# A change to a kernel

A Trainium2 kernel in raw Bass. Each change is traced through the code before it is run; then its result is given, and at the end why.

## The inputs

From the reference program:

~~~python
D_MODEL = 1024
BATCH = 1
SEQ = 256
DEPTH = 2
N_A_LAYERS = DEPTH // 2
N_B_LAYERS = DEPTH - N_A_LAYERS
D_FF = 4 * D_MODEL
NORM_EPS = 1e-6
NEG = -1e30
DIFF_HEAD_DIM = 64
DIFF_HEADS = D_MODEL // (2 * DIFF_HEAD_DIM)
Q_BLOCK = 128
REL_BUCKETS = 32
REL_MAX_DIST = 128
REL_HEADS = 2 * DIFF_HEADS
NSA_HEAD_DIM = 64
NSA_HEADS = D_MODEL // NSA_HEAD_DIM
NSA_KV_HEADS = 4
NSA_GROUP = NSA_HEADS // NSA_KV_HEADS
CMP_LEN = 32
CMP_STRIDE = 16
CMP_HIDDEN = 256
SLC_LEN = 64
SLC_TOPK = 16
SLC_FORCED_LOCAL = 2
FORCE_BONUS = 1e4
WINDOW = 512
NSA_Q_BLOCK = 32
NSA_IN_COLS = NSA_HEADS * NSA_HEAD_DIM + 3 * NSA_HEADS
KV_COLS = 6 * NSA_KV_HEADS * NSA_HEAD_DIM
N_MIXERS = 2
MLA_HEADS = 8
MLA_Q_RANK = 384
MLA_KV_RANK = 256
MLA_NOPE_DIM = 128
MLA_ROPE_DIM = 64
MLA_V_DIM = 128
ROPE_THETA = 10000.0
MOBA_HEADS = 8
MOBA_HEAD_DIM = D_MODEL // MOBA_HEADS
MOBA_BLOCK = 256
MOBA_TOP_K = 3
REL_MAX_DISTANCE = 1024
D_FF_2 = 4 * D_MODEL
RMS_EPS = 1e-6
N_MOBA_LAYERS = DEPTH // 2
def setup_inputs(seed=0):
    out = dict(first_inputs(seed))
    for name, value in second_inputs(seed + 1).items():
        if name != "x":
            out[name + "_2"] = value
    return out
def setup_inputs(seed=0):
    import zlib
    import numpy as np
    out = dict(_drawn_inputs(seed))
    spreads = {}
    factors = {'attn_norm': 4.466,
     'a_subln': 5.865,
     'kv_ada_b': 5.941,
     'kv_norm': 8.0,
     'cmp_pos': 4.32,
     'mla_q_a_norm_2': 8.0,
     'mla_q_nope_norm_2': 8.0,
     'mla_q_rope_norm_2': 8.0,
     'mla_k_nope_norm_2': 8.0,
     'mla_k_rope_norm_2': 8.0,
     'moba_q_norm_2': 8.0,
     'moba_k_norm_2': 8.0}
    for name, (base, spread) in spreads.items():
        noise = np.random.default_rng([zlib.crc32(name.encode()), seed]).standard_normal(out[name].shape)
        drawn = base * np.exp(spread * noise) if base else spread * noise
        out[name] = __import__('jax').numpy.asarray(drawn.astype(out[name].dtype))
    for name, factor in factors.items():
        out[name] = (out[name] * factor).astype(out[name].dtype)
    return out
~~~

## The kernel

This version passes the check below. Parts that the changes do not touch are left out, as marked.

~~~python
from contextlib import ExitStack
import math
import numpy as np
import concourse.bass as bass
from concourse import mybir
F32 = mybir.dt.float32
F32R = mybir.dt.float32r
I32 = mybir.dt.int32
F16 = mybir.dt.float16
BF16 = mybir.dt.bfloat16
ALU = mybir.AluOpType
ACT = mybir.ActivationFunctionType
AX = mybir.AxisListType.X
P = 128
D = 1024
T = 256
TT = T // P
KT = D // P
FF = 4 * D
W = 512
SLOTS = 10
PIECES = 5
PIECE = 1024
# ... lines 24 to 32 left out
BANKS = 4
TWO_PI = 2.0 * math.pi
# ... lines 35 to 41 stand in the diff
def slot_piece(s):
    return 4 + 2 * s + (2 if s > 4 else 0)
PARAM_ROWS = [("c", 8), ("ada_b0", 48), ("ada_b1", 48), ("kv_b", 16),
# ... lines 45 to 47 left out
def param_columns():
    col, at = {}, 0
    for name, n in PARAM_ROWS:
        col[name] = at
        at += n
    return col, at
def pow2_split(value, bits, parts):
    out = []
    for _ in range(parts - 1):
        e = math.floor(math.log2(abs(value))) if value else 0
        q = 2.0 ** (e - bits + 1)
        head = math.floor(value / q) * q
# ... lines 60 to 62 left out
def weight_plan():
    plan = []
    def feat(kt, lo, hi):
        return [((0, kt), (n, n + P)) for n in range(lo, hi, P)]
    def tok(kt, lo, hi):
        step = max(1, min(kt, PIECE // (hi - lo)))
# ... lines 69 to 76 left out
    def ada(layer, cs):
        return [((f"ada{layer}", c), (f"ada{layer}", 0, c * W), KT, W, tok(KT, 0, W)) for c in cs]
# ... lines 79 to 90 left out
    def ada_part(c, k):
        return (("ada0", c), ("ada0", 0, c * W), KT, W, [((k, k + 2), (0, W))])
    def a_v(c):
        return mat("a_in", D, 3 * D, "tttttt")[4 + c][1:3] + (W, tok(KT, 0, W))
    def a_qk(h):
        return [(("a_qk", h), ("a_in", 0, h * P), KT, P, [((0, KT), (0, P)), ((0, KT), (D, D + P))])]
    def a_v_part(c, j):
        name, kt, w, parts = a_v(c)
# ... lines 99 to 113 stand in the diff
    plan += mix(mlp("m0"), ada(0, range(10, 12)) + ada("kv", range(4)) + ada(1, range(6)))
    w_kv, b_in = mat("w_kv", D, 1536, ["f", "ft", "ft"]), mat("b_in", D, 1072, "fft")
    cmp = [(("cmp_w1", s), ("cmp_w1", s, 0), 16, 256, tok(16, 0, 256)[j:j + 1]) for j in range(4) for s in range(2)]
    q_rest = b_in[1]
    plan += ada(1, range(6, 8)) + w_kv[:2] + cmp + w_kv[2:] + b_in[:1] + b_in[2:]
    plan += [q_rest[:4] + (q_rest[4][:2],), (("b_in_end", 1),) + q_rest[1:4] + (q_rest[4][2:],)]
# ... lines 120 to 138 left out
def build(nc, dram, out):
    col, n_cols = param_columns()
    plan = weight_plan()
    chunk_of = {c[0]: c for c in plan}
    loads = [(c[0], ks, ns) for c in plan for ks, ns in c[4]]
    first_load, load_of = {}, {}
    for i, (key, ks, ns) in enumerate(loads):
        first_load.setdefault(key, i)
        load_of[key, ks[0], ns[0]] = i
# ... lines 148 to 150 left out
    for i, (key, _, _) in enumerate(pieces):
        first_piece.setdefault(key, i)
    with ExitStack() as ctx:
        def sb(name, shape, dt=F32):
            return ctx.enter_context(nc.sbuf_tensor(name, shape, dt))
        sems = {}
        def sem(name):
            if name not in sems:
                sems[name] = ctx.enter_context(nc.semaphore(name))
            return sems[name]
# ... lines 161 to 166 left out
        def in_turn(name, elements, others):
            with nc.sbuf_tensor(name, [P, elements], F32) as first:
# ... lines 169 to 181 left out
        xn = sb("xn", [P, TT, D])
# ... lines 183 to 186 left out
        ex = sb("ex", [P, ATT, STRIP])
        pt = att[:, 2 * STRIP:].rearrange("p (b c) -> p b c", c=STRIP)
        tmp = att[:, 0:2 * W].rearrange("p (b c) -> p b c", c=W)
        acc = sb("acc", [P, 3, W])
        early_sums = [ex[:, :, :].rearrange("p a c -> p (a c)")[:, i * W:(i + 1) * W] for i in range(3)] + [att[:, 0:W]]
        params = sb("params", [P, n_cols])
        mod = sb("mod", [P, 112])
        gs = sb("gs", [P, KT])
        gs2 = sb("gs2", [P, KT])
        c_col = sb("c_col", [P, KT])
# ... lines 197 to 199 left out
        ones = sb("ones", [P, 1])
        mhalf = sb("mhalf", [P, 32])
        mask = sb("mask", [P, STRIP])
        stat = sb("stat", [P, 32])
# ... lines 204 to 216 left out
        lazy_gain = {"l": gl, **{name: params[:, col[p]:col[p] + KT] for name, p in
# ... lines 218 to 220 left out
        o_lo = arena_r[:, 2048:4096].rearrange("p (j t) -> p j t", t=T)
        blocks = arena[:, 4096:6144].rearrange("p (s l g n) -> p s l g n", s=2, l=16, n=16)
# ... lines 223 to 229 stand in the diff
        p_cmp = extra[:, 0:1024].rearrange("p (t g c) -> p t g c", t=TT, c=P)
        pt_cmp = extra[:, 1024:2048].rearrange("p (g t) -> p g t", t=T)
# ... lines 232 to 279 left out
        bank = ctx.enter_context(nc.psum_tensor("bank", [P, BANKS, W], F32))
# ... lines 281 to 286 left out
        filled = [sem(f"filled{i}") for i in range(BANKS)]
        drained = [sem(f"drained{i}") for i in range(BANKS)]
        matvec_done = sem("matvec_done")
        mod_drained = sem("mod_drained")
# ... lines 291 to 297 left out
        freed = {}
        def loaded(i):
            (k0, k1), (n0, n1) = loads[i][1:]
            return wring[:, i % SLOTS, 0:(k1 - k0) * (n1 - n0)].rearrange("p (k n) -> p k n", n=n1 - n0)
        def load_wait(eng, i):
            eng.wait_ge(load_in[i % SLOTS], 16 * (i // SLOTS + 1))
        NORMS = ["a0", "m0", "kv", "m1", "l", "m2", "o", "m3"]
        uses = {}
        piece_of = {}
        n_uses = [0]
        owed = [0] * BANKS
        def bank_take(pe, key, readers=1):
            b = n_uses[0] % BANKS
            if owed[b]:
                pe.wait_ge(drained[b], owed[b])
            owed[b] += readers
            uses[key] = (b, n_uses[0] // BANKS + 1, owed[b])
            piece_of[key] = len(read_end) - 1
            n_uses[0] += 1
            return b
# ... lines 318 to 324 left out
        def keep_ahead(who, p, n=PIECES):
            while p >= 0 and next_split[who] < min(p + n, len(pieces)):
                split[who](next_split[who])
                next_split[who] += 1
        def bank_full(eng, key):
            if eng.engine in (mybir.EngineType.Activation, mybir.EngineType.DVE):
                keep_ahead("act" if eng.engine == mybir.EngineType.Activation else "dve", piece_of[key])
            b, n, _ = uses[key]
            eng.wait_ge(filled[b], n)
            return bank[:, b, :]
        def bank_emptied(eng, key):
            b, _, n = uses[key]
# ... lines 337 to 348 stand in the diff
        def matvec_index(key):
            return matvec_order.index(key)
        block = ctx.enter_context(nc.Block())
        @block.tensor
        def _(pe):
            def mod_columns(key):
                i = matvec_index(key)
                b = bank_take(pe, ("mod", key))
                pe.wait_ge(matvec_done, i + 1)
# ... lines 358 to 371 stand in the diff
                    key = (name, "turn", 2 * t + half)
                    b = bank_take(pe, key)
                    piece_of[key] = -1
                    for i in range(min(4, tiles - 4 * half)):
                        j = 4 * half + i
                        last = nc.tensor.transpose(bank[:, b, i * P:(i + 1) * P], src[:, t, j * P:(j + 1) * P],
                                                   ident[:, :])
                    last.then_inc(filled[b], 1)
            def keep_warm(n, to=None):
                if to is None:
                    b = n_uses[0] % BANKS
                    if owed[b]:
                        pe.wait_ge(drained[b], owed[b])
# ... lines 385 to 387 left out
            def turn_normed(name, t, outs=1):
                if t == 0:
                    keep_warm(10)
                pe.wait_ge(sem("normed"), TT * NORMS.index(name) + t + 1)
# ... lines 392 to 400 left out
            def turn_both(name, outs=1):
                for t in range(TT):
                    keep_warm(10)
                    pe.wait_ge(sem("normed"), TT * NORMS.index(name) + t + 1)
# ... lines 405 to 407 left out
            def turned(name, t, outs=1):
                pe.wait_ge(sem(f"{name}_split"), 2 * (t + 1) * outs)
# ... lines 410 to 441 left out
            def by_token(key, src, kt, readers=1, first_k=0, between=None, apart=False, step=None):
# ... lines 443 to 445 left out
                def part(t, p):
                    wh, wl = piece_view(whi, p), piece_view(wlo, p)
                    k0, k1 = pieces[p][1]
# ... lines 449 to 480 left out
            def gate_rows(name, first):
                pe.wait_ge(mod_drained, drained_by(first // 4, first // 4 + 1))
                for g in range(2):
                    b = bank_take(pe, (name, "gate", g))
                    for j in range(4):
                        c = first + 4 * g + j
                        last = nc.tensor.matmul(bank[:, b, j * P:(j + 1) * P], mod[:, c:c + 1].to_broadcast([P, P]),
                                                ident[:, :], start=True, stop=True)
                    last.then_inc(filled[b], 1)
            def attention(name, units, q_parts, pairs, v, dv, beside=None):
# ... lines 491 to 515 left out
                def mix(v_):
# ... lines 517 to 522 left out
                    nc.tensor.matmul(bank[:, b, dv:2 * dv], p_[:, 2 * P:3 * P], vv[:, 1, :], start=False,
                                     stop=True).then_inc(filled[b], 1)
# ... lines 525 to 543 left out
            def out_product(name, key):
# ... lines 545 to 550 left out
                def second():
                    if name == "diff":
                        pe.wait_ge(sem("diff_o_ready"), 2)
                    turn(f"{name}_o", 1, o_tok)
                    turned(f"{name}_o", 1)
                by_token((key, 0), (h_hi, h_lo), KT, between=second)
                by_token((key, 1), (h_hi, h_lo), KT, apart=True)
# ... lines 558 to 564 stand in the diff
                    if k % 2 == 0:
                        load_wait(pe, load)
                    r = 32 * (k % 4)
                    last = nc.tensor.matmul(bank[r:r + 32, b, :], c_pad[:, k, :], loaded(load)[:, k % 2, :],
                                            start=(k < 4), stop=(k >= 4), skip_group_check=True)
                    if k % 2:
                        freed[load] = (sem("late_half"), i + 1) if k < 4 else (filled[b], uses["late_rows", i][1])
                    if k == 3:
                        last.then_inc(sem("late_half"), 1)
                if k1 == KT:
                    last.then_inc(filled[b], 1)
# ... lines 576 to 581 stand in the diff
                last.then_inc(filled[b], 1)
            def lookup(s):
                b = bank_take(pe, ("bias2", s))
# ... lines 585 to 589 left out
                last.then_inc(filled[b], 1)
            def mlp(tag, ada=(), before_last=None, beside=None, inside=None):
                ada = list(ada)
# ... lines 593 to 641 left out
            def ada_rows(i):
                key = ("ada0", opening[i])
                for k in range(KT):
                    load = load_of[key, k - k % 2, 0]
                    if k % 2 == 0:
                        load_wait(pe, load)
# ... lines 648 to 653 left out
                for k in range(0, KT, 2):
                    freed[load_of[key, k, 0]] = (sem("early_half" if k < 4 else "early_rows"), i + 1)
# ... lines 656 to 666 left out
            for t in range(TT):
                pe.wait_ge(sem("normed"), t + 1)
                turn("a0", t)
# ... lines 670 to 672 left out
            ada_rows(3)
# ... lines 674 to 680 stand in the diff
                p = piece_wait()
                wh, wl = piece_view(whi, p), piece_view(wlo, p)
                k0, k1 = pieces[p][1]
                for t in range(TT):
                    for k in range(k0, k1):
# ... lines 686 to 688 left out
                    if end:
                        piece_of[key + ("tok", t)] = p - 3
                        if t == 0:
                            last.then_inc(filled[banks[0]], 1)
# ... lines 693 to 720 left out
            def diff_mix(u):
# ... lines 722 to 732 left out
                nc.tensor.matmul(o[:, P:T], p_[:, 2 * P:3 * P], v_[:, 1, :], start=False, stop=True).then_inc(
                    filled[uses["diff_o", u][0]] if u < 6 else sem("diff_mixed"), 1)
            def diff_back(u):
# ... lines 736 to 743 left out
                                               ident[:, :])
# ... lines 745 to 750 stand in the diff
                if head is None:
# ... lines 752 to 754 left out
                else:
                    b = bank_take(pe, ("a_qk", head))
# ... lines 757 to 761 left out
                if head is None:
                    for j in range(2):
                        token_piece(("a_v", 1), banks, h, j == 1)
                else:
                    qk_piece(head, b, 1)
                if slot_head(s - 3) is not None:
                    diff_back(slot_head(s - 3))
                if slot_head(s - 2) is not None:
# ... lines 770 to 779 stand in the diff
            diff_turns(6)
# ... lines 781 to 795 left out
            for c in range(2):
# ... lines 797 to 809 stand in the diff
            by_feature(("w_kv", 1), h_kv, T, name="k_slc")
            by_token(("w_kv", 1), h_kv, KT)
            q_banks = []
            def q_part(j, i):
                if j % 2 == 0 and i == 0:
                    q_banks.append(bank_take(pe, ("q", j // 2)))
# ... lines 816 to 908 left out
            def cmp_hidden():
                first = {s: [i for i, l in enumerate(loads) if l[0] == ("cmp_w1", s)] for s in range(2)}
# ... lines 911 to 928 left out
            def cmp_turned():
# ... lines 930 to 933 left out
                last.then_inc(filled[b], 1)
            def cmp_keys():
# ... lines 936 to 943 left out
                last.then_inc(filled[b], 1)
# ... lines 945 to 951 left out
                last.then_inc(filled[b], 1)
# ... lines 953 to 962 left out
            def between(b, i):
# ... lines 964 to 970 stand in the diff
            for b in range(18):
# ... lines 972 to 976 left out
                    nsa_turns(b - 1, 0)
# ... lines 978 to 984 stand in the diff
                    nsa_mix(b - 2)
# ... lines 986 to 1003 left out
            def turn_second(name, count):
                def step(t, k):
# ... lines 1006 to 1008 left out
                    pe.wait_ge(sem("x_split"), 16 * LAZY.index(name) + KT * t + k + 1)
                return step
            def out_end(key, src, banks, name):
                for t in range(TT):
                    for c in range(2):
# ... lines 1014 to 1016 left out
                        k0, k1 = pieces[p][1]
# ... lines 1018 to 1077 left out
            def in_piece(j):
# ... lines 1079 to 1082 left out
                k0, k1 = pieces[p][1]
# ... lines 1084 to 1093 left out
            def latent_turn(what):
                first, n = (0, 3) if what == "q" else (3, 2)
# ... lines 1096 to 1179 left out
            for u in range(4, 8):
                c, k0 = divmod(u - 4, 2)
# ... lines 1182 to 1239 left out
            for u in range(4, 8):
                c, k0 = divmod(u - 4, 2)
# ... lines 1242 to 1263 left out
        rstd_at = {}
        @block.vector
        def _(dve):
# ... lines 1267 to 1286 left out
            def matvec(key, k0=0, k1=KT):
                i = matvec_index(key)
                a = acc[:, i % 3, :]
                for k in range(k0, k1):
                    load = load_of[key, k - k % 2, 0]
                    w = loaded(load)[:, k % 2, :]
                    if k % 2 == 0:
                        load_wait(dve, load)
                    settle()
                    if k == 0:
                        ins = v.tensor_scalar(a, w, c_col[:, 0:1], None, ALU.mult)
                    else:
                        ins = v.scalar_tensor_tensor(a, w, c_col[:, k:k + 1], a, ALU.mult, ALU.add)
                    if k < KT - 1:
                        link(ins)
                        if k % 2:
                            freed[load] = (done, n_done[0])
                if k1 == KT:
                    ins.then_inc(matvec_done, 1)
                    freed[load] = (matvec_done, i + 1)
            def mod_drain(key):
                i = ada_index(key)
                name, c = key
                first = col[{"ada0": "ada_b0", "ada1": "ada_b1", "adakv": "kv_b"}[name]]
                src = bank_full(dve, ("mod", key))
                v.tensor_tensor(mod[:, 4 * i:4 * i + 4], src[:, 0:4], params[:, first + 4 * c:first + 4 * c + 4],
# ... lines 1313 to 1325 stand in the diff
                if tag:
                    rstd_at[tag] = k
# ... lines 1328 to 1330 left out
            def gain(dst, name, scale_col):
                dve.wait_ge(mod_drained, drained_by(*range(scale_col // 4 - 2, scale_col // 4 + 2)))
# ... lines 1333 to 1336 left out
            def split_turned(name, t, outs, tiles=KT):
                for g in (2 * t, 2 * t + 1):
                    n = min(4, tiles - 4 * (g % 2))
                    for o, (hi, lo, gn, sh) in enumerate(outs):
                        f = whole(g, o)[:, 0:n, :]
                        part = tile_part(g, n)
                        if g % 2 == 0:
# ... lines 1344 to 1353 left out
                            if o == len(outs) - 1:
                                ins[-1].then_inc(drained[uses[(name, "turn", g)][0]], 1)
# ... lines 1356 to 1442 left out
            def square_root_free(name):
                dve.wait_ge(sem("x_squared"), 2 * list(x_sums).index(name) + 2)
                sums = x_sums[name]
# ... lines 1446 to 1454 left out
            def last_of(key):
                return first_piece[key] + 3
# ... lines 1457 to 1460 left out
            def mlp(tag, ada=(), other=None, last=None):
                ada = list(ada)
                base = first_piece[(f"{tag}_w1", 0)]
                late = None
# ... lines 1465 to 1470 left out
                for j in range(64):
                    p = base + j
                    if late is not None:
                        g_low(late)
                        late = None
                    key = pieces[p][0]
                    local = p - first_piece[key]
                    if key[0].endswith("w1") and local % 2:
                        late = 2 * key[1] + local // 2
# ... lines 1480 to 1516 left out
            def gate(name):
                for g in range(2):
                    src = bank_full(dve, (name, "gate", g))
                    v.tensor_copy(gate_row[:, g * W:(g + 1) * W], src).then_inc(drained[uses[(name, "gate", g)][0]], 1)
# ... lines 1521 to 1597 left out
            v.tensor_copy(c_pad[:, :, 0], c_col[:, :]).then_inc(sem("c_ready"), 1)
            for t in range(TT):
                at = rstd(1, D, ("a0", t))
                rstd_wait()
                v.tensor_scalar(xn[:, t, :], x_res[:, t, :], rs[:, at:at + 1], None, ALU.mult).then_inc(sem("normed"), 1)
# ... lines 1603 to 1608 left out
            def opening_drain(i):
                c = opening[i]
                first = col["ada_b0"] + 4 * c
                dve.wait_ge(sem("early_columns"), i + 1)
                v.tensor_tensor(mod[:, 4 * c:4 * c + 4], early_banks[i][:, 0:4], params[:, first:first + 4],
                                ALU.add).then_inc(mod_drained, 1)
            opening_drain(0)
            opening_drain(1)
            dve.wait_ge(mod_drained, 2)
            link(v.tensor_scalar(gs[:, :], mod[:, 8:16], 1.0, None, ALU.add))
            settle()
            v.tensor_tensor(gs[:, :], gs[:, :], params[:, col["an0"]:col["an0"] + KT], ALU.mult).then_inc(
# ... lines 1621 to 1623 left out
            dve.wait_ge(mod_drained, 3)
            outs = [(h_hi, h_lo, gs, mod[:, 0:8])]
            for t in range(TT):
# ... lines 1627 to 1634 stand in the diff
            link(v.tensor_scalar(lam[:, 3:4], lam[:, 2:3], LAM_INIT, None, ALU.subtract))
# ... lines 1636 to 1658 left out
            def diff_even(u):
# ... lines 1660 to 1669 left out
                ins.then_inc(drained[uses["diff_o", u][0]] if u < 6 else sem("diff_evened"), 1)
            def diff_low(u):
# ... lines 1672 to 1680 stand in the diff
                p = slot_piece(s)
# ... lines 1682 to 1684 left out
                if slot_head(s - 3) is not None:
# ... lines 1686 to 1695 stand in the diff
                if slot_head(s - 3) is not None:
# ... lines 1697 to 1707 stand in the diff
            diff_combine(7)
# ... lines 1709 to 1721 left out
            norm("m0", [(h_hi, h_lo, gs, mod[:, 24:32])], 2,
                 lambda t: residual(("a_out", 1, "tok", t), t, 1, True), first_piece[("a_out_end", 1)])
            mlp("m0", ada_order[10:22], last=lambda: (gate("m0"), gate_use("m0")))
            gain(gs, "an1", 64 + 8)
# ... lines 1726 to 1741 stand in the diff
                dve.wait_ge(sem("pos_in"), 16)
# ... lines 1743 to 1751 left out
                v.memset(stat[:, 0:1], 0.0).then_inc(drained[uses[("w_kv", 0, s)][0]], 1)
# ... lines 1753 to 1755 left out
            v.tensor_copy(x0, src).then_inc(drained[uses["cmp_hidden"][0]], 1)
# ... lines 1757 to 1803 left out
            def cmp_weigh(half):
                dve.wait_ge(sem("cmp_exped"), half + 1)
                e_ = s_cmp2[:, :, 8 * half:8 * half + 8, 0:NCMP]
                total = c_stat[:, :, 8 * half:8 * half + 8]
# ... lines 1808 to 1856 left out
            cmp_weigh(0)
# ... lines 1858 to 1864 stand in the diff
                    nsa_copy(b - 1)
# ... lines 1866 to 1979 left out
            def latent_low(what):
                first, n = (0, 3) if what == "q" else (3, 2)
# ... lines 1982 to 2171 left out
        def _(act):
# ... lines 2173 to 2176 left out
            a.dma_start(params[:, :], dram["params"]).then_inc(sem("param_in"), 16)
# ... lines 2178 to 2260 left out
            def last_of(key):
                return first_piece[key] + 3
# ... lines 2263 to 2270 left out
            def attention(name, units, pairs):
# ... lines 2272 to 2282 left out
                def copy(v_):
# ... lines 2284 to 2286 left out
                    a.activation(pt[:, v_ % 2, :], ps_p[:, v_ % 2, 0:STRIP], ACT.Copy).then_inc(copied, 1)
# ... lines 2288 to 2300 left out
            def mlp(tag):
                for b in range(2 * FF // W):
# ... lines 2303 to 2306 left out
                    a.activation(hidden[:, b % 3, :], src, ACT.Relu).then_inc(drained[uses[key][0]], 1)
# ... lines 2308 to 2315 left out
            for c in range(4):
                act.wait_ge(sem("early_rows"), c + 1)
                a.activation(early_sums[c], early_banks[c], ACT.Copy).then_inc(sem("early_sums"), 1)
            act.wait_ge(sem("lam_dots"), 1)
            a.activation(lam[:, 4:6], lam[:, 0:2], ACT.Exp).then_inc(sem("lam_exp"), 1)
# ... lines 2321 to 2330 stand in the diff
                    bank_full(act, ("diff_o", u - 2))
                a.activation(pt[:, u % 2, :], ps_p[:, 0, 0:STRIP], ACT.Copy).then_inc(sem("diff_copied"), 1)
            def diff_exps(u):
                if u >= 2:
                    act.wait_ge(sem("diff_turned"), u - 1)
                for m in range(2):
                    for t in range(TT):
                        lo, hi = (0, P) if t == 0 else (P, STRIP)
                        act.wait_ge(sem("diff_maxed"), 4 * u + 2 * m + t + 1)
                        a.activation(ex[:, 2 * (u % 2) + m, lo:hi], sc[:, m, lo:hi], ACT.Exp, scale=-1.0,
                                     bias=nmax[:, 2 * u + m, t:t + 1],
# ... lines 2342 to 2355 left out
                             accum_out=ss[:, at + 1:at + 2]).then_inc(ss_ready, 1)
            def diff_high(u):
# ... lines 2358 to 2363 stand in the diff
            for s in range(9):
                head = HEAD_OF_SLOT[s]
# ... lines 2366 to 2372 left out
                if head is None:
                    for t in range(TT):
                        drain(("a_v", 1, "tok", t), v_tok[:, t, W:2 * W], (0, W))
                else:
                    drain(("a_qk", head), qk_t[:, head, :], (0, W), ROOT_EIGHTH)
                if slot_head(s - 3) is not None:
# ... lines 2379 to 2384 stand in the diff
            diff_exps(7)
            keep_ahead("act", p + 1)
# ... lines 2387 to 2392 left out
            diff_squares(7)
            keep_ahead("act", p + 5)
# ... lines 2395 to 2405 stand in the diff
                for par in range(2):
                    for i in range(2):
                        for g in range(2):
                            ins = a.activation(k_nsa[64 * par:64 * par + 64, w, 2 * i + g, :],
                                               src[64 * g:64 * g + 64, i * T:(i + 1) * T], ACT.Copy)
                ins.then_inc(drained[uses[(name, 0)][0]], 1)
# ... lines 2412 to 2421 left out
            def nsa_exps(b, m):
                if b >= 2:
                    act.wait_ge(sem("nsa_turned"), 2 * b - 3 + m)
                for t in range(TT):
# ... lines 2426 to 2428 left out
                    a.activation(ex[:, 2 * (b % 2) + m, lo:hi], sc[:, m, lo:hi], ACT.Exp, scale=-1.0,
                                 bias=nmax[:, i, t:t + 1], accum_out=rsum[:, i, t:t + 1]).then_inc(sem("nsa_exped"), 1)
            def nsa_copy(b):
# ... lines 2432 to 2434 left out
                a.activation(pt_nsa[b % 2][:, 1, :], ps_p[:, 0, 0:STRIP], ACT.Copy).then_inc(sem("nsa_copied_odd"), 1)
            def nsa_high(j):
                act.wait_ge(sem("nsa_mixed"), 2 * j + 2)
                a.activation(o_hi[:, j, :], ps_p[:, 1, 0:T], ACT.Copy).then_inc(sem("nsa_high"), 1)
# ... lines 2439 to 2444 left out
            a.activation(cmp_hid[:, :, 0:P], src[:, 0:256].rearrange("p (i c) -> p i c", i=2), ACT.Copy).then_inc(
                drained[uses["cmp_hid"][0]], 1)
            q_drain(0)
            q_drain(1)
            for t in range(TT):
                src = bank_full(act, ("b_in", 2, "tok", t))
                a.activation(gates[:, t, :], src[:, 0:48], ACT.Exp, scale=-1.0).then_inc(
                    drained[uses[("b_in", 2, "tok", t)][0]], 1)
# ... lines 2453 to 2455 left out
            for b in range(18):
# ... lines 2457 to 2465 left out
                if b % 2 == 0 and (b < 4 or b >= 8):
                    keep_ahead("act", p0 + (b // 2 if b < 4 else b // 2 - 2))
# ... lines 2468 to 2474 stand in the diff
                    cmp_copy(1)
            a.dma_start(pos_i[:, 0:T], dram["positions_2"][0:1, :].to_broadcast([P, T])).then_inc(sem("late_in"), 16)
# ... lines 2477 to 2493 left out
            a.activation(stat[:, 16:17], params[:, 0:1], ACT.Copy, scale=0.0).then_inc(sem("abs_ready"), 1)
            act.wait_ge(sem("abs_ready"), 2)
            a.activation(stat[:, 17:18], stat[:, 16:17], ACT.Copy, bias=math.pi / 2).then_inc(sem("abs_ready"), 1)
            a.activation(trig[:, 1, :, :], ang[:, 0, :, :], ACT.Sin).then_inc(sem("trig_ready"), 1)
            act.wait_ge(sem("abs_ready"), 3)
            a.activation(trig[:, 0, :, :], ang[:, 1, :, :], ACT.Sin, scale=-1.0, bias=stat[:, 17:18]).then_inc(
                sem("trig_ready"), 1)
            def turned_high(name, t, half):
                gn = lazy_gain[name]
                act.wait_ge(sem("x_turned"), 4 * LAZY.index(name) + 2 * t + half + 1)
# ... lines 2504 to 2561 left out
            def latent_high(what):
                first, n = (0, 3) if what == "q" else (3, 2)
# ... lines 2564 to 2716 left out
        def _(pool):
            g_ = nc.gpsimd
            g_.memset(mhalf[:, :], -0.5).then_inc(sem("mhalf_set"), 1)
# ... lines 2720 to 2722 left out
            def roots(k):
# ... lines 2724 to 2726 left out
                if eps:
                    pool.wait_ge(sem(f"{eps}_eps"), 1)
                    for t in range(TT):
                        part = slice(at + t * width // TT, at + (t + 1) * width // TT)
                        ins = g_.tensor_scalar(rs[:, part], ss[:, part], 1.0 / n, lazy_eps[eps][:, t:t + 1], ALU.mult,
                                               ALU.add)
                    ins.then_inc(sem("mean_ready"), 1)
                else:
                    g_.tensor_scalar(rs[:, at:at + width], ss[:, at:at + width], 1.0 / n, EPS, ALU.mult,
                                     ALU.add).then_inc(sem("mean_ready"), 1)
# ... lines 2737 to 2768 stand in the diff
                    h = hidden[:, b % 3, :]
                    g_.tensor_tensor(h, h, h, ALU.mult).then_inc(sem("mlp_sq"), 1)
# ... lines 2771 to 2783 stand in the diff
            for i, (key, (k0, k1), (n0, n1)) in enumerate(loads):
                if i >= SLOTS:
                    sp.wait_ge(*freed[i - SLOTS])
# ... lines 2787 to 2801 left out
                sp.dma_start(loaded(i), src).then_inc(load_in[i % SLOTS], 16)
# ... lines 2803 to 2830 left out
def param_rows(inputs):
# ... lines 2832 to 2838 left out
    for name, n in PARAM_ROWS:
        array, layer = source[name]
# ... lines 2841 to 2863 left out
    for i, (w1, w2, layer) in enumerate((("mlp_w1", "mlp_w2", 0), ("mlp_w1", "mlp_w2", 1),
                                         ("mlp_w_in_2", "mlp_w_out_2", 0), ("mlp_w_in_2", "mlp_w_out_2", 1))):
# ... lines 2866 to 2873 left out
~~~

## The check

Each version is built for the chip and then run in the instruction-level simulator with its race detector on. The run must end, and the outputs must be finite and agree with the reference within bounds. A version can fail by a data race, a semaphore race, a deadlock, NaN or inf, wrong values, a read of memory that it has not written, or a refusal by the build. The simulator fills memory that was never written with NaN and refuses most reads of bytes that still belong to an earlier tile.

## Change 1, to the kernel above

~~~diff
--- before.py
+++ after.py
@@ -35,7 +35,9 @@
 STRIP = 3 * P
 ATT = 4
 HEAD_OF_SLOT = (0, 1, 2, 3, None, 4, 5, 6, 7)
-MOD_SLOTS = (1, 4, 5)
+MOD_SLOTS = (1, 5)
+ROW_SLOTS = (0, 2, 5, 7)
+ROW_CHUNKS = (8, 9, 6, 7)
 O_ORDER = (0, 2, 4, 1, 3, 5)
 def slot_head(s):
     return HEAD_OF_SLOT[s] if 0 <= s < len(HEAD_OF_SLOT) else None
@@ -99,15 +101,13 @@
         return (("a_v", c), name, kt, w, parts[j:j + 1])
     plan += ada(0, (2, 3, 0, 1))
     plan += [a_v_part(0, 0), a_v_part(0, 1), ada_part(4, 0), a_v_part(0, 2), ada_part(4, 2), a_v_part(0, 3),
-             ada_part(4, 4), ada_part(8, 0), ada_part(4, 6)]
+             ada_part(4, 4), ada_part(4, 6)]
     for h in range(4):
-        plan += a_qk(h) + [ada_part(6, 2 * h), ada_part(*((8, 2 + 2 * h) if h < 3 else (9, 0)))]
+        plan += a_qk(h) + (ada(0, [ROW_CHUNKS[h // 2]]) if h % 2 == 0 else [])
     for j in range(4):
         plan += [a_v_part(1, j), ada_part(5, 2 * j)]
     for h in range(4, 8):
-        plan += a_qk(h) + [ada_part(7, 2 * h - 8)]
-        if h < 7:
-            plan += [ada_part(9, 2 * h - 6)]
+        plan += a_qk(h) + (ada(0, [ROW_CHUNKS[h // 2]]) if h % 2 == 0 else [])
     a_out = mat("a_out", D, D, "tt")
     plan += [c[:4] + (c[4][:3],) for c in a_out]
     plan += [(("a_out_end", i),) + c[1:4] + (c[4][3:],) for i, c in enumerate(a_out)]
@@ -223,7 +223,8 @@
         v_nsa = xn[:, 0, :].rearrange("p (w t c) -> p w t c", w=2, t=TT)
         o_sq = {"q": bias1[:, 3072:4096].rearrange("p (t c) -> p t c", t=TT),
                 "k": gate_row[:, :].rearrange("p (t c) -> p t c", t=TT)}
-        row_sums = [ex[:, :, :].rearrange("p a c -> p (a c)")[:, i * W:(i + 1) * W] for i in range(2)]
+        row_sums = [xn[:, i // 2, (i % 2) * W:(i % 2 + 1) * W] for i in range(4)]
+        row_sums += [ex[:, :, :].rearrange("p a c -> p (a c)")[:, i * W:(i + 1) * W] for i in range(2)]
         row_sums += [xn[:, 1, i * W:(i + 1) * W] for i in range(2)]
         pt_nsa = [att[:, 2 * STRIP:4 * STRIP].rearrange("p (m c) -> p m c", c=STRIP),
                   acc[:, :, :].rearrange("p a c -> p (a c)")[:, 0:2 * STRIP].rearrange("p (m c) -> p m c", c=STRIP)]
@@ -337,12 +338,11 @@
             eng.wait_ge(drained[b], n)
         ada_order = [("ada0", c) for c in range(12)] + [("adakv", c) for c in range(4)] + [("ada1", c) for c in range(12)]
         opening = (2, 3, 0, 1)
-        matvec_order = [ada_order[c] for c in (4, 6, 5, 7)] + ada_order[10:22] + ada_order[26:28]
-        drain_order = [ada_order[c] for c in opening + (4, 6, 5, 7, 8, 9)] + ada_order[10:]
+        matvec_order = [ada_order[c] for c in (4, 5)] + ada_order[10:22] + ada_order[26:28]
+        drain_order = [ada_order[c] for c in opening + (4, 8, 9, 5, 6, 7)] + ada_order[10:]
         def drained_by(*chunks):
             return max(drain_order.index(ada_order[c]) for c in chunks) + 1
-        early = (ada_order[8:10], [xn[:, 0, i * W:(i + 1) * W] for i in range(2)], xn[:, 1, 0:W])
-        late = ada_order[22:26]
+        late = [ada_order[c] for c in ROW_CHUNKS] + ada_order[22:26]
         ROOT_EIGHTH = math.sqrt(0.125)
         def ada_index(key):
             return ada_order.index(key)
@@ -358,14 +358,6 @@
                 for j in range(4):
                     last = nc.tensor.matmul(bank[:, b, j:j + 1], acc[:, i % 3, j * P:(j + 1) * P], ones[:, 0:1],
                                             start=True, stop=True)
-                last.then_inc(filled[b], 1)
-            def pool_columns(all_sums, key, total):
-                b = bank_take(pe, key)
-                pe.wait_ge(sem("pool_matvec"), total)
-                for c, sums in enumerate(all_sums):
-                    for j in range(4):
-                        last = nc.tensor.matmul(bank[:, b, 4 * c + j:4 * c + j + 1], sums[:, j * P:(j + 1) * P],
-                                                ones[:, 0:1], start=True, stop=True)
                 last.then_inc(filled[b], 1)
             def turn(name, t, src=xn, tiles=KT):
                 for half in range(2):
@@ -558,7 +550,7 @@
             def late_rows(i, k0=0, k1=KT):
                 key = late[i]
                 b = bank_take(pe, ("late_rows", i)) if k0 == 0 else uses["late_rows", i][0]
-                if i < 2:
+                if i < 6:
                     piece_of["late_rows", i] = -1
                 for k in range(k0, k1):
                     load = load_of[key, k - k % 2, 0]
@@ -576,6 +568,8 @@
             def late_columns(i):
                 bank_emptied(pe, ("late_rows", i))
                 b = bank_take(pe, ("late_mod", i))
+                if i < 4:
+                    piece_of["late_mod", i] = -1
                 for j in range(4):
                     last = nc.tensor.matmul(bank[:, b, j:j + 1], row_sums[i][:, j * P:(j + 1) * P], ones[:, 0:1],
                                             start=True, stop=True)
@@ -674,7 +668,6 @@
             ada_columns(3)
             h = (h_hi, h_lo)
             out_of = (hk_hi, hk_lo)
-            turned("a0", TT - 1)
             def token_banks(key):
                 return [bank_take(pe, key + ("tok", t)) for t in range(TT)]
             def token_piece(key, banks, src, end):
@@ -745,6 +738,8 @@
                 last.then_inc(sem("diff_backed"), 1)
             banks = token_banks(("a_v", 0))
             for j in range(4):
+                if j % 2 == 0:
+                    pe.wait_ge(sem("a0_split"), TT + j)
                 token_piece(("a_v", 0), banks, h, j == 3)
             for s in range(9):
                 head = HEAD_OF_SLOT[s]
@@ -770,10 +765,11 @@
                     diff_mix(slot_head(s - 2))
                 if s in MOD_SLOTS:
                     mod_columns(matvec_order[MOD_SLOTS.index(s)])
-                if s == 7:
-                    gate_rows("a0", 16)
-            pe.wait_ge(matvec_done, 4)
-            pool_columns([acc[:, 0, :]] + early[1], "early_mod", 2)
+                if s in ROW_SLOTS:
+                    late_rows(ROW_SLOTS.index(s))
+                if s - 1 in ROW_SLOTS:
+                    late_columns(ROW_SLOTS.index(s - 1))
+            gate_rows("a0", 16)
             out_banks = [token_banks(("a_out", 0))]
             pe.wait_ge(sem("diff_low"), 4)
             token_piece(("a_out", 0), out_banks[0], out_of, False)
@@ -797,13 +793,13 @@
                 token_piece(("a_out", c), out_banks[c], out_of, True)
             mlp("m0", ada_order[10:22], lambda: gate_rows("m0", 40))
             for t in range(TT):
-                late_rows(t)
+                late_rows(4 + t)
                 if t:
                     keep_warm(10)
                 pe.wait_ge(sem("normed"), TT * NORMS.index("kv") + t + 1)
                 turn("kv", t)
             for t in range(TT):
-                late_columns(t)
+                late_columns(4 + t)
             turned("kv", TT - 1, 2)
             h_kv = (hk_hi, hk_lo)
             by_feature(("w_kv", 0), h_kv, W)
@@ -964,7 +960,7 @@
                 if b < 4:
                     q_part(6 + b // 2, 2 * (b % 2) + i)
                 elif b < 8:
-                    late_rows(b // 2, 4 * (b % 2) + 2 * i, 4 * (b % 2) + 2 * i + 2)
+                    late_rows(4 + b // 2, 4 * (b % 2) + 2 * i, 4 * (b % 2) + 2 * i + 2)
                 elif b < 18:
                     slot = b // 2 - 4
                     o_part(*((0, 0), (0, 2), (1, 0), (1, 2), (0, 4))[slot], 2 * (b % 2) + i)
@@ -978,7 +974,7 @@
                 if b == 2:
                     gate_rows("n1", 64 + 16)
                 if b in (6, 8):
-                    late_columns(b // 2 - 1)
+                    late_columns(4 + b // 2 - 1)
                 if b == 8:
                     cmp_turn(1)
                 if b >= 2:
@@ -1313,13 +1309,6 @@
                                 ALU.add).then_inc(drained[uses[("mod", key)][0]], 1)
                 bank_emptied(dve, ("mod", key))
                 v.memset(stat[:, 1:2], 0.0).then_inc(mod_drained, 1)
-            def pool_drain(key, first, n, bias, bias_col):
-                src = bank_full(dve, key)
-                at = col[bias] + bias_col
-                v.tensor_tensor(mod[:, 4 * first:4 * (first + n)], src[:, 0:4 * n], params[:, at:at + 4 * n],
-                                ALU.add).then_inc(drained[uses[key][0]], 1)
-                bank_emptied(dve, key)
-                v.memset(stat[:, 1:2], 0.0).then_inc(mod_drained, n)
             def rstd(width, n, tag=None, eps=None):
                 k = len(rstd_calls)
                 rstd_calls.append((width, n, eps))
@@ -1627,8 +1616,8 @@
                 split_even("a0", t, outs)
             opening_drain(3)
             for t in range(TT):
+                keep_ahead("dve", t, 1)
                 split_odd("a0", t, outs)
-                keep_ahead("dve", t, 1)
             dve.wait_ge(sem("lam_exp"), 1)
             link(v.tensor_tensor(lam[:, 2:3], lam[:, 5:6], lam[:, 4:5], ALU.subtract))
             settle()
@@ -1672,9 +1661,18 @@
                 dve.wait_ge(sem("diff_high"), u + 1)
                 v.scalar_tensor_tensor(hk_lo[:, u, :], ps_p[:, 1, 0:T], stat[:, 8:9], hk_hi[:, u, :].bitcast(F32),
                                        ALU.mult, ALU.subtract).then_inc(sem("diff_low"), 1)
+            def late_drain(i):
+                key = ("late_mod", i)
+                layer, c = late[i]
+                src = bank_full(dve, key)
+                first, at = ada_index(late[i]), col["ada_b" + layer[3:]] + 4 * c
+                v.tensor_tensor(mod[:, 4 * first:4 * first + 4], src[:, 0:4], params[:, at:at + 4],
+                                ALU.add).then_inc(drained[uses[key][0]], 1)
+                bank_emptied(dve, key)
+                v.memset(stat[:, 1:2], 0.0).then_inc(mod_drained, 1)
             for j in range(4):
+                keep_ahead("dve", j, 3)
                 matvec(matvec_order[0], 2 * j, 2 * j + 2)
-                keep_ahead("dve", j)
             dve.wait_ge(sem("bias_in"), 16)
             for s in range(9):
                 head = HEAD_OF_SLOT[s]
@@ -1686,10 +1684,9 @@
                     diff_even(slot_head(s - 3))
                 if head is None:
                     for j in range(4):
-                        matvec(matvec_order[2], 2 * j, 2 * j + 2)
+                        matvec(matvec_order[1], 2 * j, 2 * j + 2)
                         keep_ahead("dve", p + j)
                 else:
-                    matvec(matvec_order[1 if head < 4 else 3], 2 * (head % 4), 2 * (head % 4) + 2)
                     keep_ahead("dve", p + 1)
                 if slot_head(s - 1) is not None:
                     diff_combine(slot_head(s - 1))
@@ -1697,11 +1694,12 @@
                     diff_low(slot_head(s - 3))
                 if s in MOD_SLOTS:
                     mod_drain(matvec_order[MOD_SLOTS.index(s)])
-                if s == 7:
-                    gate("a0")
+                if s - 2 in ROW_SLOTS:
+                    late_drain(ROW_SLOTS.index(s - 2))
             p = slot_piece(9)
             keep_ahead("dve", p)
-            pool_drain("early_mod", 7, 3, "ada_b0", 28)
+            late_drain(3)
+            gate("a0")
             diff_scores(7)
             diff_even(5)
             keep_ahead("dve", p + 1)
@@ -1726,16 +1724,8 @@
             gain(gs2, "kvn", 48 + 8)
             norm("kv", [(h_hi, h_lo, gs, mod[:, 64:72]), (hk_hi, hk_lo, gs2, mod[:, 48:56])], 4,
                  lambda t: [y_residual("m0", True, t, n) for n in range(2)], last_of(("m0_w2", 7)))
-            def late_drain(i):
-                key = ("late_mod", i)
-                src = bank_full(dve, key)
-                at = col["ada_b1"] + 24 + 4 * i
-                v.tensor_tensor(mod[:, 4 * (22 + i):4 * (23 + i)], src[:, 0:4], params[:, at:at + 4],
-                                ALU.add).then_inc(drained[uses[key][0]], 1)
-                bank_emptied(dve, key)
-                v.memset(stat[:, 1:2], 0.0).then_inc(mod_drained, 1)
-            late_drain(0)
-            late_drain(1)
+            late_drain(4)
+            late_drain(5)
             v.memset(blocks[:, :, :, :, NCMP:16].rearrange("p s l g n -> p (s l) (g n)"), 0.0)
             for s in range(2):
                 src = bank_full(dve, ("w_kv", 0, s))
@@ -1858,7 +1848,7 @@
             p0 = first_piece[("b_in_end", 1)]
             for b in range(18):
                 if b in (7, 9):
-                    late_drain((b - 3) // 2)
+                    late_drain(4 + (b - 3) // 2)
                 if b < 16:
                     nsa_scores(b)
                 if 1 <= b <= 16:
@@ -2321,10 +2311,11 @@
             a.activation(stat[:, 8:9], params[:, col["subln"]:col["subln"] + 1], ACT.Copy,
                          scale=1.0 - LAM_INIT).then_inc(sem("subln_ready"), 1)
             act.wait_ge(sem("gains_ready"), 1)
+            keep_ahead("act", 0, 1)
             act.wait_ge(mod_drained, 4)
             for t in range(TT):
                 split_turned("a0", t, [(h_hi, h_lo, gs, mod[:, 0:8])])
-                keep_ahead("act", t, 1)
+                keep_ahead("act", t + 1, 1)
             def diff_copy(u):
                 act.wait_ge(sem("diff_turned"), u + 1)
                 if u >= 2:
@@ -2358,6 +2349,9 @@
                 act.wait_ge(sem("diff_backed"), u + 1)
                 a.activation(hk_hi[:, u, :], ps_p[:, 1, 0:T], ACT.Identity, scale=stat[:, 8:9]).then_inc(
                     sem("diff_high"), 1)
+            def late_sums(i):
+                key = ("late_rows", i)
+                a.activation(row_sums[i], bank_full(act, key), ACT.Copy).then_inc(drained[uses[key][0]], 1)
             for t in range(TT):
                 drain(("a_v", 0, "tok", t), v_tok[:, t, 0:W], (0, W))
             act.wait_ge(sem("subln_ready"), 1)
@@ -2379,6 +2373,8 @@
                     diff_high(slot_head(s - 3))
                 if slot_head(s - 2) is not None:
                     diff_squares(slot_head(s - 2))
+                if s in ROW_SLOTS:
+                    late_sums(ROW_SLOTS.index(s))
             p = slot_piece(9)
             keep_ahead("act", p)
             diff_copy(6)
@@ -2395,11 +2391,8 @@
             diff_high(7)
             norm("m0", [(h_hi, h_lo, gs, mod[:, 24:32])], 2, ready=(3, 4), last=first_piece[("a_out_end", 1)])
             mlp("m0")
-            def late_sums(i):
-                key = ("late_rows", i)
-                a.activation(row_sums[i], bank_full(act, key), ACT.Copy).then_inc(drained[uses[key][0]], 1)
             norm("kv", [(h_hi, h_lo, gs, mod[:, 64:72]), (hk_hi, hk_lo, gs2, mod[:, 48:56])], 4, ready=(6, 8),
-                 last=last_of(("m0_w2", 7)), beside=late_sums)
+                 last=last_of(("m0_w2", 7)), beside=lambda t: late_sums(4 + t))
             def nsa_kv(w):
                 name = ("k_slc", "k_win")[w]
                 src = bank_full(act, (name, 0))
@@ -2468,7 +2461,7 @@
                 if b == 4:
                     q_drain(3)
                 if b in (5, 7):
-                    late_sums((b - 1) // 2)
+                    late_sums(4 + (b - 1) // 2)
                 if b == 6:
                     cmp_exp(1)
                 if b == 9:
@@ -2737,32 +2730,6 @@
                 pool.wait_ge(sem("mean_ready"), k + 1)
                 g_.tensor_tensor(rs[:, at:at + width], rs[:, at:at + width], mhalf[:, 0:width],
                                  ALU.pow).then_inc(rstd_ready, 1)
-            def matvec_steps(key, total, term, k0, k1):
-                for k in range(k0, k1):
-                    load = load_of[key, k - k % 2, 0]
-                    if k % 2 == 0:
-                        load_wait(pool, load)
-                    w = loaded(load)[:, k % 2, :]
-                    ins = g_.tensor_scalar(term if k else total, w, c_col[:, k:k + 1], None, ALU.mult)
-                    ins.then_inc(sem("pool_terms"), 1)
-                    n_terms[0] += 1
-                    if k % 2:
-                        freed[load] = (sem("pool_terms"), n_terms[0])
-                    pool.wait_ge(sem("pool_terms"), n_terms[0])
-                    if k:
-                        ins = g_.tensor_tensor(total, term, total, ALU.add)
-                        if k < KT - 1:
-                            ins.then_inc(sem("pool_terms"), 1)
-                            n_terms[0] += 1
-                            pool.wait_ge(sem("pool_terms"), n_terms[0])
-                if k1 == KT:
-                    ins.then_inc(sem("pool_matvec"), 1)
-                    n_matvecs[0] += 1
-                    pool.wait_ge(sem("pool_matvec"), n_matvecs[0])
-            def matvecs(keys, sums, term):
-                for key, total in zip(keys, sums):
-                    matvec_steps(key, total, term, 0, KT)
-            n_terms, n_matvecs = [0], [0]
             def squares(tag):
                 for b in range(2 * FF // W):
                     pool.wait_ge(sem("mlp_ghi"), 16 * int(tag[1]) + b + 1)
@@ -2771,13 +2738,7 @@
             for k in range(len(rstd_calls)):
                 if k in squared_before:
                     squares(squared_before[k])
-                if k == rstd_at[("diff", 0)]:
-                    pool.wait_ge(sem("a0_split"), 4)
-                    matvec_steps(early[0][0], early[1][0], early[2], 0, KT)
                 roots(k)
-                if rstd_at[("diff", 0)] <= k < rstd_at[("diff", 4)]:
-                    step = 2 * (k - rstd_at[("diff", 0)])
-                    matvec_steps(early[0][1], early[1][1], early[2], step, step + 2)
             squares("m3")
         @block.sync
         def _(sp):
~~~

### Trace

1. Hunks in order.
 - Constants: `MOD_SLOTS = (1, 5)`, `ROW_SLOTS = (0, 2, 5, 7)`, `ROW_CHUNKS = (8, 9, 6, 7)`.
 - Plan: chunks 8, 9, 6, 7 become whole `ada` chunks after heads 0, 2, 4, 6.
 - `row_sums`: four 512-column views of `xn` are put in front.
 - `matvec_order`, `drain_order`, `late`: reordered; the `early` list goes.
 - PE: `pool_columns` goes; `late_rows`/`late_columns` get `piece_of = -1` for the new indices; `turned("a0", TT - 1)` becomes two waits on `a0_split`.
 - PE slot loop: `late_rows` and `late_columns` are added; `gate_rows("a0", 16)` moves from slot 7 to after slot 8.
 - PE later: the old late indices shift by 4.
 - DVE: `pool_drain` goes, `late_drain` moves up, matvecs are reduced, `gate("a0")` moves after the loop, `keep_ahead` moves.
 - ACT: `late_sums` moves up and runs in `ROW_SLOTS`; the old indices shift by 4.
 - Pool: its matvecs, `pool_terms` and `pool_matvec` go.

2. Do plan and consumers agree? `ada(0, [ROW_CHUNKS[h // 2]])` gives h=0 chunk 8, h=2 chunk 9, h=4 chunk 6, h=6 chunk 7. `HEAD_OF_SLOT` puts heads 0, 2, 4, 6 in slots 0, 2, 5, 7, which is `ROW_SLOTS`. `tok(8, 0, 512)` has step min(8, 1024//512) = 2, so each chunk is four loads of two k. `late_rows` looks up `load_of[key, k - k % 2, 0]` on that grid. This closes.

3. Does `mod_drained` count in `drain_order`? The opening gives 4. DVE then does chunk 4 at s=1 (5), `late_drain(0)` = chunk 8 at s=2 (6), `late_drain(1)` = chunk 9 at s=4 (7), chunk 5 at s=5 (8), `late_drain(2)` = chunk 6 at s=7 (9), and `late_drain(3)` = chunk 7 after the loop (10). The list is `opening + (4, 8, 9, 5, 6, 7)`. `gate_rows("a0", 16)` asks for chunks 4 and 5, value 8, reached at s=5. This closes.

4. Is `row_sums` written before it is read? For i=0, ACT runs `a.activation(row_sums[i], bank_full(act, key), ACT.Copy)` at s=0, and PE `late_columns(0)` at s=1 starts with `bank_emptied(pe, ("late_rows", i))`, which that activation satisfies. The `xn` views were last read by the `a0` splits. PE waits for `a0_split` 4 before `late_rows(0)`, whose `filled` increment ACT awaits. The operands are fp32 PSUM to SBUF on ScalarE, which is legal. Indices 4 to 7 keep the old views in the old order, and `late[4:8]` is the old `ada_order[22:26]`. This closes.

5. `a0_split` waits: at j=0 the threshold is `TT + j` = 2, and at j=2 it is 4. The deleted `turned("a0", 1)` asked for 2·2·1 = 4, so the final threshold is kept. DVE traces `split_even` for both t before `split_odd` for both t, which matches 2 for the even groups. The increments themselves are left out, so this is not closed completely.

6. Removed Pool work: the printed waits on `pool_matvec` and `pool_terms` all sit in removed blocks, and PE `pe.wait_ge(matvec_done, 4)` goes too. DVE now increments `matvec_done` for chunks 4 and 5 first, and `mod_columns` waits for 1 and 2. This closes.

7. Bank rotation is the remaining concern: `b = n_uses[0] % BANKS`, and `pe.wait_ge(drained[b], owed[b])` waits for the use four takes earlier. PE in slot 8, with n the take of `("diff_o", 5)` in `diff_mix(slot_head(6))`, where `slot_head(6)` = 5:
 - n: `diff_o` 5
 - n+1: `("late_mod", 3)`, since s-1 = 7 is in `ROW_SLOTS`
 - n+2, n+3: the two `gate_rows("a0", 16)` banks
 - n+4, n+5: `token_banks(("a_out", 0))`
 The first `a_out` take lands on the bank of `diff_o` 5 and must wait until it is drained.

8. Who drains `diff_o` 5? DVE: `ins.then_inc(drained[uses["diff_o", u][0]] if u < 6 else sem("diff_evened"), 1)` in `diff_even(u)`. In the loop it runs for `slot_head(s - 3)`, so s=8 gives u=4. u=5 comes only after the loop, in the order `late_drain(3)`, `gate("a0")`, `diff_scores(7)`, `diff_even(5)`.

9. Can DVE reach `diff_even(5)` while PE waits at n+4? `late_drain(3)` needs n+1, which is issued. `gate("a0")` needs n+2 and n+3. Take n+2 waits on take n-2 and n+3 on take n-1. With one a_qk take and one `diff_o` take per slot these are `late_rows` 3 and `a_qk` 7. ACT drains them in slots 7 and 8, before its own tail. So DVE gets as far as `diff_scores(7)`.

10. Where does PE compute head 7's scores? They need `qk_t[:, 7, :]`, which ACT drains in slot 8 from bank `a_qk` 7. PE fills that bank with `qk_piece(head, b, 1)` in slot 8. After it the loop body shows only `diff_back(s-3)`, `diff_mix(s-2)`, `mod_columns`, `late_rows` and `late_columns`. The code from there to `diff_turns(6)` is all in the hunk: `gate_rows`, `out_banks = [token_banks(("a_out", 0))]`, the wait on `diff_low` and one `token_piece`. No score product for head 7 is among them, so it can only come at or after `diff_turns(6)`, behind the blocked bank take. The body of DVE `diff_scores` is left out, but it processes head 7's score products, and for other heads it fits the one-slot lag before `diff_combine(s-1)`.

11. Did the old order have this cycle? There the gate banks were taken in slot 7, and after `diff_o` 5 came only `early_mod` at n+1, then `a_out` at n+2 and n+3. Those landed on the banks of takes n-2 and n-1, the second gate bank and `a_qk` 7, both drained without `diff_even(5)`. Moving two gate takes after `diff_o` 5 pushes `a_out` onto its bank. The cycle is new.

12. Can another engine break it? Only DVE signals that drain. ACT's `bank_full(act, ("diff_o", u - 2))` is a wait and drains nothing. The wait for 4 on `diff_low` comes after the take.

13. Remaining places: `gate` on DVE after `late_drain(3)` follows PE's order n+1, n+2, n+3. The shifted late indices (`4 + t`, `4 + b // 2`, `4 + b // 2 - 1`, `4 + (b - 1) // 2`, `4 + (b - 3) // 2`, and the plain 4 and 5 of `late_drain`) give 4 to 7 throughout. The moved `keep_ahead` calls rest on left-out code.

14. Weighing: the forecast is a hang at the end of the attention slots. PE waits in `token_banks(("a_out", 0))` for `diff_even(5)`; DVE waits in `diff_scores(7)` for score products PE has not issued. It holds on every schedule, because both are in-order waits. The uncertainty is the omitted bodies of `diff_scores` and `diff_mix`. The `a0_split` thresholds are a smaller risk.

Verdict before the run: it deadlocks (chance of passing: 9 in 100).

### Result

The version deadlocked.

~~~text
DeadlockException: Deadlock detected!
simulate(): machine quiescent with 17 timeline(s) still parked — deadlock:
  core 0 I-12759: parked on SemWait { wait: SyncWait { sync_type: semaphore, id: 137, ant_name: Some("diff_turned"), wait_mode: sem_ge_imm, wait_value: Some(7), wait_reg: None }, receive_overhead_ns: 4 }
  core 0 I-15014: parked on SemWait { wait: SyncWait { sync_type: semaphore, id: 124, ant_name: Some("ss_ready"), wait_mode: sem_ge_imm, wait_value: Some(9), wait_reg: None }, receive_overhead_ns: 35 }
  core 0 I-15407: parked on SemWait { wait: SyncWait { sync_type: semaphore, id: 121, ant_name: Some("lo_ready"), wait_mode: sem_ge_imm, wait_value: Some(30), wait_reg: None }, receive_overhead_ns: 0 }
[cut]
~~~

## Trying a fix

Steps 7 to 10 found this cycle. `diff_turned` 7 is ACT's wait in `diff_copy(6)`, before PE's `diff_turns(6)`; `ss_ready` 9 and `lo_ready` 30 likely trail it. PE's and DVE's lines are cut. Taking the gate banks before `diff_o` 5 moves `a_out` off its bank.

~~~diff
--- before.py
+++ after.py
@@ -763,4 +763,6 @@
                     diff_back(slot_head(s - 3))
                 if slot_head(s - 2) is not None:
+                    if s == 8:
+                        gate_rows("a0", 16)
                     diff_mix(slot_head(s - 2))
                 if s in MOD_SLOTS:
@@ -770,5 +772,4 @@
                 if s - 1 in ROW_SLOTS:
                     late_columns(ROW_SLOTS.index(s - 1))
-            gate_rows("a0", 16)
             out_banks = [token_banks(("a_out", 0))]
             pe.wait_ge(sem("diff_low"), 4)
~~~

From `a_qk` 7 the takes become gate, gate, `diff_o` 5, `late_mod` 3, then `a_out`. The gates land on `a_qk` 6 and `diff_o` 4, `diff_o` 5 on `late_rows` 3, and `a_out` on the gates, which DVE drains before `diff_scores(7)`. `diff_back(4)` precedes the gates, so `diff_even(4)` has likely run. The main risk is a later fault that the hang hid, such as a race around `row_sums` or the shifted chunks. Chance of passing: 80 in 100.

The patched version passed the check.

The pass bears out the bank cycle, in the simulator only: the patched version was not run on a chip. The patch cures it and leaves DVE's order alone. It gives up the place of the gate takes after slot 8: the second now waits for `diff_even(4)` before `diff_mix(5)`, which `diff_back(4)` likely awaited already. That reading rests on a left-out body.

## Why change 1 failed

The deciding rule comes from the code: with `BANKS = 4`, a take waits for the drain of the take four earlier, so that drain must not need work that PE issues behind the take. Before the change the gate takes stood ahead of `diff_o` 5, and only `early_mod` came between it and `a_out`. In-order semaphore waits in a circle would hang a chip too (not run).

The trace in hindsight. The forecast was right, and steps 7 to 10 decided it; their take list and DVE's printed order hold. Step 11 correctly names what protected the earlier kernel. Step 10 rested on the left-out body of `diff_scores` and on where PE issues head 7's scores; the pass after moving only the gate takes supports it. The open doubts on `a0_split` in step 5 and the moved `keep_ahead` calls in step 13 are settled for the simulator, since the patched version keeps those lines.

To carry over. When a take of a round-robin PSUM bank is added, removed or moved past other takes, recount which earlier take each later one lands on, and check that its drain does not wait on work the blocked engine has yet to issue.
